# A change to a kernel

A Trainium2 kernel in Tile for eight cores. Each change is traced through the code before it is run; then its result is given, and at the end why.

## The inputs

From the reference program:

~~~python
D_MODEL = 2048
BATCH = 1
SEQ = 256
DEPTH = 1
GRID_W = 64
N_DIFF_HEADS = 8
DIFF_QK_DIM = 64
DIFF_V_DIM = 2 * DIFF_QK_DIM
DIFF_QK_COLS = N_DIFF_HEADS * 2 * DIFF_QK_DIM
DIFF_WIDTH = N_DIFF_HEADS * DIFF_V_DIM
Q_BLOCK = 128
N_NA_HEADS = 8
NA_HEAD_DIM = 128
NA_WIDTH = N_NA_HEADS * NA_HEAD_DIM
NA_KR_MAX = 8
NA_KC = 16
NA_SPAN = 2 * NA_KC
IN_COLS = 2 * DIFF_QK_COLS + DIFF_WIDTH + 3 * NA_WIDTH + 2 * D_MODEL
D_FF = 5632
CONV_W = 3
LN_EPS = 1e-5
RMS_EPS = 1e-5
DEEPNORM_ALPHA = (2.0 * DEPTH) ** 0.25
DEEPNORM_BETA = (8.0 * DEPTH) ** -0.25
kernel_name = "hybrid_diffattn_natten_convffn_deepnorm"
_drawn_inputs = setup_float32
def setup_float32(seed: int = 0) -> dict:
    key = jax.random.key(0)
    ks = jax.random.split(key, 21)
    f32 = jnp.float32
    n = lambda k, shape, s: jax.random.normal(k, shape, f32) * s
    L = DEPTH
    return {
        "x": jax.random.normal(ks[0], (BATCH, SEQ, D_MODEL), f32),
        "w_in": n(ks[1], (L, D_MODEL, IN_COLS), D_MODEL ** -0.5),
        "b_in": n(ks[2], (L, IN_COLS), 0.02),
        "lam_q1": n(ks[3], (L, DIFF_QK_DIM), 0.1),
        "lam_k1": n(ks[4], (L, DIFF_QK_DIM), 0.1),
        "lam_q2": n(ks[5], (L, DIFF_QK_DIM), 0.1),
        "lam_k2": n(ks[6], (L, DIFF_QK_DIM), 0.1),
        "subln_g": 1.0 + n(ks[7], (L, DIFF_V_DIM), 0.02),
        "rpb": n(ks[8], (L, N_NA_HEADS, 2 * NA_KR_MAX - 1, 2 * NA_KC - 1), 0.02),
        "w_branch_a": n(ks[9], (L, DIFF_WIDTH, D_MODEL), DIFF_WIDTH ** -0.5),
        "w_branch_b": n(ks[10], (L, NA_WIDTH, D_MODEL), NA_WIDTH ** -0.5),
        "w_out": n(ks[11], (L, D_MODEL, D_MODEL), DEEPNORM_BETA * D_MODEL ** -0.5),
        "ln1_g": 1.0 + n(ks[12], (L, D_MODEL), 0.02),
        "ln1_b": n(ks[13], (L, D_MODEL), 0.02),
        "w_up": n(ks[14], (L, D_MODEL, 2 * D_FF), D_MODEL ** -0.5),
        "conv_w": n(ks[15], (L, CONV_W, 2 * D_FF), CONV_W ** -0.5),
        "conv_b": n(ks[16], (L, 2 * D_FF), 0.02),
        "w_down": n(ks[17], (L, D_FF, D_MODEL), DEEPNORM_BETA * D_FF ** -0.5),
        "ln2_g": 1.0 + n(ks[18], (L, D_MODEL), 0.02),
        "ln2_b": n(ks[19], (L, D_MODEL), 0.02),
    }
def setup_float32(seed=0):
    import zlib
    import numpy as np
    out = dict(_drawn_inputs(seed))
    spreads = {}
    factors = {'lam_q1': 8.0,
     'lam_k1': 6.632,
     'lam_q2': 34.297,
     'lam_k2': 3.084,
     'subln_g': 8.0,
     'rpb': 64.0,
     'ln1_g': 2.77,
     'conv_b': 6.401,
     'ln2_g': 8.067,
     'ln2_b': 8.287,
     'ln1_b': 6.197}
    for name, (base, spread) in spreads.items():
        noise = np.random.default_rng([zlib.crc32(name.encode()), seed]).standard_normal(out[name].shape)
        drawn = base * np.exp(spread * noise) if base else spread * noise
        out[name] = __import__('jax').numpy.asarray(drawn.astype(out[name].dtype))
    for name, factor in factors.items():
        out[name] = (out[name] * factor).astype(out[name].dtype)
    return out
def setup_inputs():
    return {k: jnp.asarray(v).astype(jnp.bfloat16) for k, v in setup_float32(0).items()}
~~~

## The kernel

This version passes the check below.

~~~python
import contextlib
import math
import ml_dtypes
import numpy as np
import concourse.bass as bass
import concourse.tile as tile
from concourse import mybir
F32 = mybir.dt.float32
BF16 = mybir.dt.bfloat16
ACT = mybir.ActivationFunctionType
ALU = mybir.AluOpType
AX = mybir.AxisListType
ALL = ("core_a", "core_b", "hbm")
ALPHA = 2.0 ** 0.25
LAMBDA_INIT = 0.8 - 0.6 * math.exp(0.0)
EPS = 1e-5
SEGS = ((0, 128), (128, 128))
DEPTH = 3
ENGINES = {
    mybir.EngineType.PE,
    mybir.EngineType.DVE,
    mybir.EngineType.Activation,
    mybir.EngineType.Pool,
    mybir.EngineType.SP,
}
GROUPS = [list(range(8))]
def input_shard_spec():
    return {
        "x": (None, None, ALL),
        "ln1_g": (None, ALL),
        "ln1_b": (None, ALL),
        "w_branch_a": (None, None, ALL),
        "w_branch_b": (None, None, ALL),
        "w_out": (None, None, ALL),
        "w_down": (None, None, ALL),
        "ln2_g": (None, ALL),
        "ln2_b": (None, ALL),
    }
P_SLOPE, P_QSCALE, P_LAM, P_RMS, P_GAIN, P_GAIN1 = 0, 2, 4, 5, 6, 7
def _consts():
    p = np.arange(128)
    ident = np.eye(128)
    q = np.arange(256).reshape(2, 128)
    k = np.arange(256)
    alib = -np.abs(q[:, :, None] - k[None, None, :]).transpose(1, 0, 2).reshape(128, 512)
    c = p % 64
    kc = k % 64
    start = np.clip(c - 8, 0, 48)
    valid = (kc[None, :] >= start[:, None]) & (kc[None, :] < start[:, None] + 16)
    mask = np.where(valid, 0.0, -1e30)
    flip = np.zeros((128, 128))
    for rr in range(2):
        for j in range(64):
            flip[rr * 64 + j, rr * 64 + 63 - j] = 1.0
    tables = np.stack(
        [np.concatenate([alib, 0 * flip], axis=1), np.concatenate([mask, mask, flip], axis=1)]
    )
    par = np.zeros((8, 128, 8))
    for r in range(8):
        kind, i = r % 2, r // 2
        if kind == 0:
            par[r, :, P_SLOPE] = 2.0 ** -(2 * i + 1)
            par[r, :, P_SLOPE + 1] = 2.0 ** -(2 * i + 2)
            par[r, 0:64, P_QSCALE] = 0.125
            par[r, 64:128, P_QSCALE + 1] = 0.125
            par[r, :, P_LAM] = 1.0
            par[r, :, P_RMS] = -0.5
            par[r, :, P_GAIN] = 1.0 - LAMBDA_INIT
        else:
            par[r, :, P_SLOPE : P_SLOPE + 2] = 1.0
            par[r, :, P_QSCALE] = 128.0 ** -0.5
            par[r, :, P_GAIN1] = 1.0
    return ident, tables, par
def kernel(tc: tile.TileContext, ins: dict, outs: list) -> None:
    with tc.manual_schedule(engines=ENGINES):
        _kernel(tc, ins, outs)
def _kernel(tc, ins, outs):
    nc = tc.nc
    out = outs[0]
    PE, V, S, P = nc.tensor, nc.vector, nc.scalar, nc.gpsimd
    def flat(name, offset, ap):
        t = ins[name]
        base = t[tuple(slice(None) for _ in t.shape)]
        return bass.AP(base.tensor, base.offset + offset, ap)
    ident_np, tables_np, par_np = _consts()
    ident_d = nc.inline_tensor(ident_np.astype(ml_dtypes.bfloat16), name="c_ident")
    tables_d = nc.inline_tensor(tables_np.astype(ml_dtypes.bfloat16), name="c_tables")
    par_d = nc.inline_tensor(par_np.astype(np.float32), name="c_par")
    with (
        tc.sbuf_pool(name="sb", bufs=1) as sb,
        tc.psum_pool(name="pp", bufs=8) as pp,
    ):
        early_cm = tc.sbuf_pool(name="early", bufs=1)
        early = early_cm.__enter__()
        def ps(shape, dtype=F32):
            return pp.tile(shape, dtype, tag="ps", name="ps")
        def mm(o, w, r, start, stop):
            PE.matmul(o, w, r, start=start, stop=stop, skip_group_check=True)
        xT = sb.tile([128, 16, 256], BF16, name="xT")
        oh_all = [sb.tile([128, 8, 256], BF16, name=f"oh_all{h}") for h in range(2)]
        y_all = [sb.tile([128, 8, 2, 128], BF16, name=f"y_all{s}") for s in range(2)]
        u_all = sb.tile([128, 2, 8, 2, 129], BF16, name="u_all")
        st_all = sb.tile([8, 2, 256], F32, name="st_all")
        g_all = sb.tile([128, 5, 8, 256], BF16, name="g_all")
        gt_all = sb.tile([128, 4, 256], BF16, name="gt_all")
        s2_all = [sb.tile([128, 8, 6], F32, name=f"s2_all{s}") for s in range(2)]
        o_all = [sb.tile([128, 8, 256], BF16, name=f"o_all{s}") for s in range(2)]
        ident = sb.tile([128, 128], BF16, name="ident")
        xo = sb.tile([128, 2, 256], BF16, name="xo")
        wq = early.tile([128, 16, 256], BF16, name="wq")
        wk_ = early.tile([128, 16, 256], BF16, name="wk_")
        wv = early.tile([128, 16, 256], BF16, name="wv")
        wg = early.tile([128, 2, 16, 256], BF16, name="wg")
        cst = early.tile([128, 640], BF16, name="cst")
        stg = early.tile([8, 128], BF16, name="stg")
        sts = early.tile([5, 128], BF16, name="sts")
        stc = early.tile([128, 128], BF16, name="stc")
        vec = sb.tile([128, 8], F32, name="vec")
        lvec = sb.tile([128, 5], F32, name="lvec")
        cvec = sb.tile([128, 44], F32, name="cvec")
        wa = sb.tile([128, 8, 256], BF16, name="wa")
        wb = sb.tile([128, 8, 256], BF16, name="wb")
        wo = sb.tile([128, 16, 256], BF16, name="wo")
        wu = sb.tile([128, 16, 1408], BF16, name="wu")
        par = sb.tile([128, 8], F32, name="par")
        bv = early.tile([1, 256], BF16, name="bv")
        lamv = early.tile([128, 4, 64], BF16, name="lamv")
        rel = early.tile([128, 2, 2, 256], BF16, name="rel")
        g2 = sb.tile([128, 256], BF16, name="g2")
        b2 = sb.tile([128, 256], BF16, name="b2")
        def mat(name):
            return ins[name][0]
        queue = []
        def load(dst, src, depth=None, after=None):
            i = nc.sync.dma_start(out=dst, in_=src)
            waits = [] if after is None else [after]
            if depth is not None and len(queue) >= depth:
                waits.append(queue[-depth])
            for w in waits:
                tc.add_manual_dep(
                    i.ins, w.ins.name,
                    mybir.DependencyInfo(mybir.DependencyClass.Sync, mybir.DependencyReason.DATA),
                    reason="loads give way to exchanges",
                )
            queue.append(i)
        ones = sb.tile([128, 128], BF16, name="ones")
        onesm = sb.tile([8, 128], F32, name="onesm")
        epst = sb.tile([128, 1], F32, name="epst")
        onet = sb.tile([128, 1], F32, name="onet")
        wmt = early.tile([128, 512], BF16, name="wmt")
        xot = sb.tile([128, 2, 256], BF16, name="xot")
        def body(cc, stack):
            sems = list(cc.sems)
            def bcast(dst, src, pat, **how):
                s = sems.pop(0)
                n = cc.remote_dma_broadcast_einops(dst, src, remote_sem=s, repeat=pat, **how)
                cc.wait_inc(s, n, acquire=[dst])
            nc.sync.dma_start(out=xo[:], in_=ins["x"][0].rearrange("(t p) c -> p t c", p=128))
            S.dma_start(out=ident[:], in_=ident_d[:, :])
            pid = nc.partition_id()
            kind, pair = pid & 1, pid >> 1
            col0 = kind * 3072 + pair * 256
            S.preload_act_table_set("natural_log_exp_and_others")
            P.memset(stc[:], 0.0)
            V.memset(ones[:], 1.0)
            V.memset(onesm[:], 1.0 / 2048.0)
            V.memset(epst[:], EPS)
            V.memset(onet[:], 1.0)
            V.memset(wmt[:], 0.0)
            bi = ins["b_in"]
            w2 = mat("w_in").rearrange("(k p) c -> p k c", p=128)
            def load_qkv(dst, g, ks, after=None):
                for k in ks:
                    load(dst[:, k : k + 4, :], w2[:, k : k + 4, bass.ds(col0 + g * 1024, 256)], after=after)
            def load_gate(g):
                for k in range(0, 16, 4):
                    load(wg[:, g, k : k + 4, :], w2[:, k : k + 4, bass.ds(pid * 256 + 6144 + 2048 * g, 256)])
            load_qkv(wq, 0, (0, 4))
            for g in range(2):
                S.dma_start(
                    out=stg[2 * g : 2 * g + 2, :],
                    in_=bi[0, bass.ds(col0 + g * 1024, 256)].rearrange("(m c) -> m c", c=128),
                )
            for g in range(2):
                S.dma_start(
                    out=stg[4 + 2 * g : 6 + 2 * g, :],
                    in_=bi[0, bass.ds(pid * 256 + 6144 + 2048 * g, 256)].rearrange("(m c) -> m c", c=128),
                )
            S.dma_start(out=par[:], in_=par_d[bass.ds(pid, 1), :, :].rearrange("o p f -> p (o f)"))
            warm = ps([128, 512])
            px = ps([128, 2, 256], BF16)
            for m in range(2):
                for t in range(2):
                    PE.transpose(px[:, m, t * 128 : (t + 1) * 128], xo[:, t, m * 128 : (m + 1) * 128], ident[:])
            V.tensor_copy(xot[:, 0, :], px[:, 0, :])
            xcopy = S.copy(xot[:, 1, :], px[:, 1, :])
            for _ in range(10):
                mm(warm[:], ident[:], wmt[:], True, True)
            for m in range(2):
                bcast(xT[:, m::2, :], xot[:, m, :], "R p t -> S p R t")
            for i, n in enumerate(("lam_q1", "lam_k1", "lam_q2", "lam_k2")):
                P.dma_start(out=lamv[:, i, :], in_=flat(n, 0, [[0, 128], [1, 64]]))
            for h in range(2):
                for t in range(2):
                    for rr in range(2):
                        (P if h == 0 else S).dma_start(
                            out=rel[rr * 64 : (rr + 1) * 64, h, t, :].rearrange("p (r c) -> p r c", r=4),
                            in_=flat(
                                "rpb", pair * 930 + (h * 465 + (7 - 2 * t - rr) * 31 - 48), [[1, 64], [31, 4], [1, 64]]
                            ),
                        )
            P.dma_start(out=sts[0:1, :], in_=ins["subln_g"][0:1, :])
            for j, n in enumerate(("ln1_g", "ln1_b")):
                P.dma_start(out=sts[1 + 2 * j : 3 + 2 * j, :], in_=ins[n][0, :].rearrange("(m c) -> m c", c=128))
            P.dma_start(out=bv[:], in_=bi[0:1, bass.ds(col0 + 2048, 256)])
            for t in range(4):
                src = ins["conv_w"][0, t, :] if t < 3 else ins["conv_b"][0, :]
                src = src.rearrange("(g c) -> g c", c=5632)
                for g in range(2):
                    P.dma_start(
                        out=stc[11 * t + 5 * g : 11 * t + 5 * g + 5, :],
                        in_=src[g, bass.ds(pid * 704, 640)].rearrange("(i c) -> i c", c=128),
                    )
                    P.dma_start(
                        out=stc[11 * t + 10 : 11 * t + 11, 64 * g : 64 * g + 64],
                        in_=src[g : g + 1, bass.ds(pid * 704 + 640, 64)],
                    )
            P.dma_start(out=g2[:], in_=flat("ln2_g", 0, [[0, 128], [1, 256]]))
            P.dma_start(out=b2[:], in_=flat("ln2_b", 0, [[0, 128], [1, 256]]))
            load_qkv(wq, 0, (8, 12), after=xcopy)
            load_qkv(wk_, 1, range(0, 16, 4))
            load(cst[:], tables_d[bass.ds(kind, 1), :, :].rearrange("o p f -> p (o f)"))
            load_qkv(wv, 2, range(0, 16, 4))
            load_gate(0)
            load_gate(1)
            def load_to(dst, n, kk, after=None):
                src = mat(n).rearrange("(k p) c -> p k c", p=128)
                for k in range(0, kk, 4):
                    load(dst[:, k : k + 4], src[:, k : k + 4], DEPTH, after)
            load_to(wa, "w_branch_a", 8)
            load_to(wb, "w_branch_b", 8)
            wup = mat("w_up").rearrange("(k p) (g c) -> p k g c", p=128, c=5632)
            up_parts = {
                "g0": (0, 0, 256, 0, 4), "v0": (1, 0, 256, 768, 4), "vt": (1, 640, 64, 704, 8),
                "g1": (0, 256, 448, 256, 2), "v1": (1, 256, 384, 1024, 2),
            }
            chunks = [(part, k) for part in up_parts for k in range(0, 16, up_parts[part][4])]
            def load_up(n, after, depth=DEPTH):
                for _ in range(min(n, len(chunks))):
                    part, k = chunks.pop(0)
                    g, c0, c1, d0, kk = up_parts[part]
                    load(
                        wu[:, k : k + kk, d0 : d0 + c1], wup[:, k : k + kk, g, bass.ds(pid * 704 + c0, c1)], depth, after
                    )
            tmp_cm = tc.sbuf_pool(name="tmp", bufs=1, reuse_waits="tile")
            tmp = tmp_cm.__enter__()
            def v1(r):
                return vec[:, r : r + 1]
            def qk_mm(pq, w, order):
                for k in order:
                    for h in range(2):
                        mm(pq[:, h, :], w[:, k, h * 128 : (h + 1) * 128], xT[:, k, :], k == 0 and h == 0, k == 15)
            pq = ps([128, 2, 256])
            qk_mm(pq, wq, (0, 2, 4, 6, 1, 3, 5, 7, *range(8, 16)))
            pvec = ps([128, 8], BF16)
            PE.transpose(pvec[:], stg[:], ident[0:8, 0:8])
            V.tensor_copy(vec[:], pvec[:])
            qz = tmp.tile([128, 2, 2, 256], BF16, name="qz")
            bq1 = tmp.tile([128, 2], F32, name="bq1")
            V.tensor_scalar(bq1[:], vec[:, 0:2], par[:, P_QSCALE + 1 : P_QSCALE + 2], None, ALU.mult)
            for h in range(2):
                V.tensor_scalar(qz[:, h, 0, :], pq[:, h, :], v1(h), par[:, P_QSCALE : P_QSCALE + 1], ALU.add, ALU.mult)
            for h in range(2):
                S.activation(
                    qz[:, h, 1, :], pq[:, h, :], ACT.Identity, bias=bq1[:, h : h + 1],
                    scale=par[:, P_QSCALE + 1 : P_QSCALE + 2],
                )
            slid = tmp.tile([128, 2, 128], BF16, name="slid")
            for h in range(2):
                V.tensor_scalar(slid[:, h, :], ident[:], par[:, P_SLOPE + h : P_SLOPE + h + 1], None, ALU.mult)
            lprod = tmp.tile([128, 2, 64], F32, name="lprod")
            V.tensor_tensor(lprod[:], lamv[:, 0::2, :], lamv[:, 1::2, :], ALU.mult)
            ldot = tmp.tile([128, 2], F32, name="ldot")
            V.tensor_reduce(ldot[:], lprod[:], AX.X, ALU.add)
            lexp = tmp.tile([128, 2], F32, name="lexp")
            S.activation(lexp[:], ldot[:], ACT.Exp)
            nlam = tmp.tile([128, 1], F32, name="nlam")
            V.tensor_scalar(nlam[:], lexp[:, 1:2], lexp[:, 0:1], -LAMBDA_INIT, ALU.subtract, ALU.add)
            V.tensor_tensor(nlam[:], nlam[:], par[:, P_LAM : P_LAM + 1], ALU.mult)
            pk = ps([128, 2, 256])
            qk_mm(pk, wk_, range(16))
            kk_ = [tmp.tile([128, 256], BF16, name=f"kk{h}") for h in range(2)]
            S.activation(kk_[0][:], pk[:, 0, :], ACT.Identity, bias=v1(2))
            V.tensor_scalar(kk_[1][:], pk[:, 1, :], v1(3), None, ALU.add)
            am = [tmp.tile([128, 2, 256], BF16, name=f"am{h}") for h in range(2)]
            held = []
            def normalise(h, t, sm, pe):
                rc = tmp.tile([128, 2], F32, name="rc", bufs=2)
                V.reciprocal(rc[:], sm[:])
                V.tensor_scalar(pe[:, 1, :], pe[:, 1, :], rc[:, 1:2], nlam[:], ALU.mult, ALU.mult)
                V.scalar_tensor_tensor(am[h][:, t, :], pe[:, 0, :], rc[:, 0:1], pe[:, 1, :], ALU.mult, ALU.add)
            for h in range(2):
                for t in range(2):
                    sc = ps([128, 2, 256])
                    mm(
                        sc[:], slid[:, h, :],
                        cst[:, t * 256 : (t + 1) * 256].unsqueeze(1).broadcast_to((128, 2, 256)), True, False,
                    )
                    mm(sc[:, 0, :], cst[:, 512:640], rel[:, h, t, :], False, False)
                    for j in range(2):
                        mm(sc[:, j, :], qz[:, h, j, t * 128 : (t + 1) * 128], kk_[h][:], False, True)
                    nm = tmp.tile([128, 2], F32, name="nm", bufs=4)
                    V.tensor_reduce(nm[:], sc[:], AX.X, ALU.max, negate=True)
                    sm = tmp.tile([128, 2], F32, name="sm", bufs=4)
                    pe = tmp.tile([128, 2, 256], F32, tag="pe", name="pe", bufs=4)
                    for j in range(2):
                        S.activation(
                            pe[:, j, :], sc[:, j, :], ACT.Exp, bias=nm[:, j : j + 1], accum_out=sm[:, j : j + 1]
                        )
                    held.append((h, t, sm, pe))
            for args in held:
                normalise(*args)
            vt = [tmp.tile([128, 256], BF16, name=f"vt{t}") for t in range(2)]
            def value_mm(t):
                pv = ps([128, 256])
                for k in range(16):
                    mm(pv[:], xT[:, k, t * 128 : (t + 1) * 128], wv[:, k, :], k == 0, False)
                mm(pv[:], ones[0:1, :], bv[:], False, True)
                S.copy(vt[t][:], pv[:])
            value_mm(0)
            pg = {}
            sig = [sb.tile([128, 4, 128], F32, name=f"sig{s}") for s in range(2)]
            def gate_mm(g, s, k0, k1):
                if k0 == 0:
                    pg[g, s] = ps([128, 2, 128])
                for k in range(k0, k1):
                    for m in range(2):
                        mm(
                            pg[g, s][:, m, :], wg[:, g, k, m * 128 : (m + 1) * 128],
                            xT[:, k, s * 128 : (s + 1) * 128], k == 0 and m == 0, k == 15,
                        )
            def sigmoid(g, s):
                zt = tmp.tile([128, 2, 128], F32, name="zt", bufs=2)
                for m in range(2):
                    V.tensor_scalar(zt[:, m, :], pg[g, s][:, m, :], v1(4 + 2 * g + m), -80.0, ALU.add, ALU.max)
                d = sig[s][:, 2 * g : 2 * g + 2, :]
                S.activation(d, zt[:], ACT.Exp, scale=-1.0)
                S.activation(d, d, ACT.Ln, bias=onet[:])
                S.activation(d, d, ACT.Exp, scale=-1.0)
            po = [None, None]
            osq = tmp.tile([128, 2, 256], BF16, name="osq")
            orl = tmp.tile([128, 2, 256], F32, name="orl")
            oh = sb.tile([128, 2, 256], BF16, name="oh")
            def turn(h):
                pt = ps([128, 2, 256], BF16)
                for kt in range(2):
                    for t in range(2):
                        PE.transpose(
                            pt[:, kt, t * 128 : (t + 1) * 128], am[h][:, t, kt * 128 : (kt + 1) * 128], ident[:]
                        )
                aT = tmp.tile([128, 2, 256], BF16, name=f"aT{h}")
                V.tensor_copy(aT[:], pt[:])
                return aT
            def weigh(h, aT):
                po[h] = ps([128, 256])
                for kt in range(2):
                    mm(po[h][:], vt[kt][:, h * 128 : (h + 1) * 128], aT[:, kt, :], kt == 0, kt == 1)
                S.activation(osq[:, h, :], po[h][:], ACT.Square)
            def rms(h):
                pss = ps([128, 256])
                mm(pss[:], ones[:], osq[:, h, :], True, True)
                S.activation(orl[:, h, :], pss[:], ACT.Ln, bias=epst[:], scale=1.0 / 128.0)
                S.activation(orl[:, h, :], orl[:, h, :], ACT.Exp, scale=par[:, P_RMS : P_RMS + 1])
                i = V.scalar_tensor_tensor(oh[:, h, :], po[h][:], sgl[:], orl[:, h, :], ALU.mult, ALU.mult)
                bcast(oh_all[h][:], oh[:, h, :], "R p f -> S p R f")
                return i
            aT0 = turn(0)
            value_mm(1)
            aT1 = turn(1)
            weigh(0, aT0)
            gate_mm(0, 0, 0, 4)
            weigh(1, aT1)
            pl = ps([128, 5], BF16)
            PE.transpose(pl[:], sts[:], ident[0:5, 0:5])
            V.tensor_copy(lvec[:], pl[:])
            sgl = sb.tile([128, 1], F32, name="sgl")
            V.tensor_scalar(sgl[:], lvec[:, 0:1], par[:, P_GAIN : P_GAIN + 1], par[:, P_GAIN1 : P_GAIN1 + 1], ALU.mult, ALU.add)
            gate_mm(0, 0, 4, 8)
            rms(0)
            gate_mm(0, 0, 8, 16)
            mark = rms(1)
            load_to(wo, "w_out", 16, mark)
            load_up(1, mark)
            gate_mm(1, 0, 0, 16)
            sigmoid(0, 0)
            gate_mm(0, 1, 0, 16)
            sigmoid(1, 0)
            sigmoid(0, 1)
            pxm = ps([128, 256])
            for k in range(2):
                mm(pxm[:], ones[:], xT[:, k, :], k == 0, k == 1)
            xa = sb.tile([128, 2, 256], F32, name="xa")
            pab = [ps([128, 2, 2, 128]) for _ in range(2)]
            def branch_mm(s, h):
                for m in range(2):
                    for j in range(2):
                        w = (wa, wb)[j]
                        for i in range(4):
                            mm(
                                pab[s][:, m, j, :], w[:, 2 * i + h, m * 128 : (m + 1) * 128],
                                oh_all[h][:, 2 * i + j, s * 128 : (s + 1) * 128],
                                (h, j, m, i) == (0, 0, 0, 0), h == 1 and i == 3,
                            )
            def branch_out(s):
                ysend = sb.tile([128, 2, 128], BF16, name=f"ysend{s}")
                yt = tmp.tile([128, 2, 2, 128], F32, tag="pe", name="yt", bufs=4)
                sg = sig[s][:].rearrange("p (j m) f -> p m j f", m=2)
                for m in range(2):
                    V.tensor_tensor(yt[:, m], pab[s][:, m], sg[:, m], ALU.mult)
                    i = V.tensor_tensor(ysend[:, m], yt[:, m, 0], yt[:, m, 1], ALU.add)
                bcast(y_all[s][:], ysend[:], "R p m f -> S p R m f")
                return i
            branch_mm(0, 0)
            branch_mm(0, 1)
            load_up(3, branch_out(0))
            for m in range(2):
                V.scalar_tensor_tensor(xa[:, m, :], pxm[:], -1.0 / 256.0, xot[:, m, :], ALU.mult, ALU.add)
            gate_mm(1, 1, 0, 16)
            sigmoid(1, 1)
            branch_mm(1, 0)
            branch_mm(1, 1)
            load_up(1, branch_out(1))
            pcv = ps([128, 128], BF16)
            PE.transpose(pcv[:], stc[:], ident[:])
            V.tensor_copy(cvec[:], pcv[:, 0:44])
            tmp_cm.__exit__(None, None, None)
            early_cm.__exit__(None, None, None)
            late = stack.enter_context(tc.sbuf_pool(name="late", bufs=1, reuse_waits="tile"))
            wk = stack.enter_context(tc.sbuf_pool(name="wk", bufs=2, reuse_waits="tile"))
            wd = late.tile([128, 8, 5, 256], BF16, name="wd")
            wdt = late.tile([128, 4, 256], BF16, name="wdt")
            u = late.tile([128, 2, 256], F32, name="u")
            stsend = sb.tile([1, 2, 256], F32, name="stsend")
            uqs = []
            for s, (t0, n) in enumerate(SEGS):
                usend = late.tile([128, 2, 129], BF16, name=f"usend{s}")
                uq = late.tile([128, 2, 2, n], BF16, name=f"uq{s}")
                V.tensor_copy(usend[:, :, 128:129], lvec[:, 1 + 2 * s : 3 + 2 * s].unsqueeze(2))
                ph = ps([128, 2, 128])
                for m in range(2):
                    for k in range(16):
                        mm(ph[:, m, :], wo[:, k, m * 128 : (m + 1) * 128], y_all[s][:, k // 2, k % 2, :], k == 0, k == 15)
                us = u[:, :, t0 : t0 + n]
                V.scalar_tensor_tensor(us, xa[:, :, t0 : t0 + n], ALPHA, ph[:], ALU.mult, ALU.add)
                V.tensor_scalar(usend[:, 0, 0:n], u[:, 0, t0 : t0 + n], lvec[:, 1:2], None, ALU.mult)
                mark = S.activation(usend[:, 1, 0:n], u[:, 1, t0 : t0 + n], ACT.Copy, scale=lvec[:, 2:3])
                bcast(u_all[:, s], usend[:], "R p m f -> S p R m f")
                if s == 0:
                    load_up(2, mark)
                V.tensor_copy(uq[:, 0], us)
                S.activation(uq[:, 1], us, ACT.Square)
                uqs.append(uq)
            def stats(s):
                pst = ps([1, 2, 128])
                for m in range(2):
                    mm(pst[:], ones[:, 0:1], uqs[s][:, :, m, :], m == 0, m == 1)
                return V.tensor_copy(stsend[:, :, s * 128 : s * 128 + 128], pst[:])
            stats(0)
            def load_down():
                for i in (0, 1, 5, 2, 3, 4):
                    if i == 5:
                        for q in range(4):
                            load(
                                wdt[:, q, :],
                                flat("w_down", (640 + 16 * q) * 256, [[704 * 256, 8], [256, 16], [1, 256]]), 6,
                            )
                        continue
                    for r in (0, 4):
                        load(
                            wd[:, r : r + 4, i, :],
                            flat("w_down", (r * 704 + i * 128) * 256, [[256, 128], [704 * 256, 4], [1, 256]]), 6,
                        )
            def wcol(m):
                return 640 if m == 10 else m * 128 if m < 5 else 128 + m * 128
            def up_mm(pu, m, s):
                c = wcol(m)
                for k in range(16):
                    rhs = u_all[:, :, k // 2, k % 2, :] if s is None else u_all[:, s, k // 2, k % 2, :]
                    o = pu[:] if s is None else pu[:, s, :]
                    mm(o, wu[:, k, c : c + 128], rhs, k == 0, k == 15)
            order = [0, 5, 1, 6, 10, 2, 7, 3, 8, 4, 9]
            NF = 3
            pus = [ps([128, 2, 129]) for _ in range(NF)]
            for i in range(NF):
                up_mm(pus[i], order[i], 0)
                if i == 0:
                    mark = stats(1)
                    load_up(99, mark, 5)
                    load_down()
                    bcast(st_all[:], stsend[:], "R p j f -> S (R p) j f")
            up_mm(pus[0], order[0], 1)
            pmv = ps([128, 2, 256])
            mm(pmv[:], onesm[:], st_all[:], True, True)
            nmean = late.tile([128, 256], F32, name="nmean")
            V.tensor_scalar(nmean[:], pmv[:, 0, :], -1.0, None, ALU.mult)
            msq = late.tile([128, 256], F32, name="msq")
            S.activation(msq[:], pmv[:, 0, :], ACT.Square)
            rstd = late.tile([128, 256], F32, name="rstd")
            V.tensor_tensor(rstd[:], pmv[:, 1, :], msq[:], ALU.subtract)
            S.activation(rstd[:], rstd[:], ACT.Ln, bias=epst[:])
            S.activation(rstd[:], rstd[:], ACT.Exp, scale=-0.5)
            ag = late.tile([128, 4], F32, name="ag")
            P.tensor_scalar(ag[:], lvec[:, 1:5], ALPHA, None, ALU.mult)
            cs = late.tile([128, 11], F32, name="cs")
            P.tensor_tensor(cs[:], cvec[:, 0:11], cvec[:, 11:22], ALU.add)
            P.tensor_tensor(cs[:], cs[:], cvec[:, 22:33], ALU.add)
            r2 = rstd[:].rearrange("p (s t) -> p s t", s=2)
            nm2 = nmean[:].rearrange("p (s t) -> p s t", s=2)
            glu, todo = {}, []
            x1t = late.tile([128, 2, 256], F32, name="x1t")
            x1a = late.tile([128, 2, 256], BF16, name="x1a")
            def folded(m, pu):
                c12 = wk.tile([128, 2], F32, name="c12", bufs=3)
                S.copy(c12[:], pu[:, :, 128])
                cbx = wk.tile([128, 1], F32, name="cbx", bufs=3)
                S.activation(
                    cbx[:], c12[:, 1:2], ACT.Identity, bias=cvec[:, 33 + m : 34 + m], scale=cs[:, m : m + 1]
                )
                hb = wk.tile([128, 258], F32, name="hb", bufs=3)
                S.mul(hb[:, 0:258:257], c12[:, 1:2].broadcast_to((128, 2)), -1.0)
                return m, pu, c12, cbx, hb
            def shifted(m, pu, c12, cbx, hb):
                hin = hb[:, 1:257]
                V.scalar_tensor_tensor(
                    hin.rearrange("p (s t) -> p s t", s=2), nm2, c12[:, 0:1], pu[:, :, 0:128], ALU.mult, ALU.add
                )
                P.tensor_tensor(hin, hin, rstd[:], ALU.mult)
                cx = wk.tile([128, 256], F32, name="cx")
                S.activation(cx[:], hin, ACT.Identity, bias=cbx[:], scale=cvec[:, 11 + m : 12 + m])
                return m, hb, cx
            def gated(m, hb, cx):
                V.scalar_tensor_tensor(cx[:], hb[:, 0:256], cvec[:, m : m + 1], cx[:], ALU.mult, ALU.add)
                cv = wk.tile([128, 256], BF16, name="cv")
                V.scalar_tensor_tensor(cv[:], hb[:, 2:258], cvec[:, 22 + m : 23 + m], cx[:], ALU.mult, ALU.add)
                if m == 10:
                    gl = wk.tile([64, 256], BF16, name="glt", bufs=1)
                    S.activation(gl[:], cv[0:64, :], ACT.Gelu)
                    vv = wk.tile([64, 256], BF16, name="vvt", bufs=1)
                    V.tensor_copy(vv[:], cv[64:128, :])
                    def tail():
                        gts = late.tile([64, 256], BF16, name="gts")
                        V.tensor_tensor(gts[:], gl[:], vv[:], ALU.mult)
                        bcast(gt_all[:], gts[:], "R (q a) f -> S (R a) q f", sizes={"a": 16})
                    todo.append(tail)
                elif m < 5:
                    gl = wk.tile([128, 256], BF16, name="gl", bufs=4)
                    S.activation(gl[:], cv[:], ACT.Gelu)
                    glu[m] = gl
                else:
                    i = m - 5
                    gs = late.tile([128, 256], BF16, name=f"gs{i}")
                    V.tensor_tensor(gs[:], glu[i][:], cv[:], ALU.mult)
                    bcast(g_all[:, i], gs[:], "R p f -> S p R f")
            def step(idx, m):
                if idx < NF:
                    pu = pus[idx]
                    if idx > 0:
                        up_mm(pu, m, 1)
                else:
                    pu = ps([128, 2, 129])
                    up_mm(pu, m, None)
                return folded(m, pu)
            NT = len(order)
            fold, held = step(0, order[0]), None
            S.preload_act_table(ACT.Gelu)
            for idx in range(NT):
                cur = fold
                if idx + 1 < NT:
                    fold = step(idx + 1, order[idx + 1])
                nxt = shifted(*cur)
                while todo:
                    todo.pop(0)()
                if held is not None:
                    gated(*held)
                held = nxt
                if idx in (3, 4, 5, 6):
                    m = (idx - 3) // 2
                    if idx % 2:
                        P.tensor_tensor(x1t[:, m, :], u[:, m, :], nmean[:], ALU.add)
                    else:
                        P.tensor_tensor(x1t[:, m, :], x1t[:, m, :], rstd[:], ALU.mult)
                if idx == 8:
                    for m in range(2):
                        S.activation(
                            x1a[:, m, :], x1t[:, m, :], ACT.Identity, bias=ag[:, 2 + m : 3 + m], scale=ag[:, m : m + 1]
                        )
            gated(*held)
            S.preload_act_table_set("natural_log_exp_and_others")
            pd = [ps([128, 256]) for _ in range(2)]
            def down_mm(s, i):
                t0 = s * 128
                if i == 5:
                    for q in range(4):
                        mm(pd[s][:], gt_all[:, q, t0 : t0 + 128], wdt[:, q, :], False, False)
                else:
                    for r in range(8):
                        mm(pd[s][:], g_all[:, i, r, t0 : t0 + 128], wd[:, r, i, :], i == 0 and r == 0, i == 4 and r == 7)
            for i in (0, 1, 5):
                for s in range(2):
                    down_mm(s, i)
            for s in range(2):
                for m in range(2):
                    mm(pd[s][:, m * 128 : (m + 1) * 128], x1a[:, m, s * 128 : (s + 1) * 128], ident[:], False, False)
            gp, rs2, nmr, mv = [], [], [], []
            for s in range(2):
                for i in (2, 3, 4):
                    down_mm(s, i)
            def spread(s):
                s2 = late.tile([128, 6], F32, name=f"s2send{s}")
                V.bn_stats(s2[:], pd[s][:])
                bcast(s2_all[s][:], s2[:], "R p f -> S p R f")
                gpt = late.tile([128, 256], F32, name=f"gpt{s}")
                V.tensor_tensor(gpt[:], pd[s][:], g2[:], ALU.mult)
                return gpt
            def finish(s, gpt):
                mv = sb.tile([128, 2], F32, name=f"mv{s}")
                V.bn_aggr(mv[:], s2_all[s][:])
                rs = sb.tile([128, 1], F32, name=f"rs2{s}")
                S.activation(rs[:], mv[:, 1:2], ACT.Ln, bias=epst[:])
                S.activation(rs[:], rs[:], ACT.Exp, scale=-0.5)
                nb = sb.tile([128, 1], F32, name=f"nb{s}")
                V.tensor_scalar(nb[:], mv[:, 0:1], rs[:], -1.0, ALU.mult, ALU.mult)
                tt = wk.tile([128, 256], F32, name="tt")
                V.scalar_tensor_tensor(tt[:], g2[:], nb[:], b2[:], ALU.mult, ALU.add)
                osend = late.tile([128, 256], BF16, name=f"osend{s}")
                return osend, V.scalar_tensor_tensor(osend[:], gpt[:], rs[:], tt[:], ALU.mult, ALU.add)
            def store(s):
                return nc.sync.dma_start(
                    out=out[0, s * 128 : (s + 1) * 128, :], in_=o_all[s][:].rearrange("p r f -> p (r f)")
                )
            o0, _ = finish(0, spread(0))
            p1 = spread(1)
            bcast(o_all[0][:], o0[:], "R p f -> S p R f")
            o1, last = finish(1, p1)
            bcast(o_all[1][:], o1[:], "R p f -> S p R f")
            tc.add_manual_dep(
                store(0).ins, last.ins.name,
                mybir.DependencyInfo(mybir.DependencyClass.Sync, mybir.DependencyReason.DATA),
                reason="the last exchange goes first",
            )
            store(1)
        shared = [xT, *oh_all, *y_all, u_all, st_all, g_all, gt_all, *s2_all, *o_all]
        with (
            tc.collective(replica_groups=GROUPS, shared_outs=[t[:] for t in shared], sems=20) as cc,
            contextlib.ExitStack() as stack,
        ):
            body(cc, stack)
~~~

## The check

Each version is built for the chip and then run in the instruction-level simulator with its race detector on. The run must end, and the outputs must be finite and agree with the reference within bounds. A version can fail by a data race, a semaphore race, a deadlock, NaN or inf, wrong values, a read of memory that it has not written, or a refusal by the build. The simulator fills memory that was never written with NaN and refuses most reads of bytes that still belong to an earlier tile. Tile gives a tile its slot at its first write; tiles of one tag take their slots in the order in which the code first writes them, while other ready work may be reordered; a deadlock over slots is found when the kernel is built. The race detector takes semaphore waits and drains, with what follows from them, as order. Queue order serves between TensorE's matmuls and transposes, except in the row-tile case below; on another engine it does not order a compute instruction's write after an earlier compute instruction's read, whatever the distance. It also counts as data races, when nothing orders them, two engines on one PSUM bank and 32-partition quadrant, reads included; two matmuls from different row tiles of one tiling mode into one bank and quadrant; and two Pool instructions in which different Q7 cores both read or both write the same 16 partitions, the cores being counted from each operand's start partition. A wait on an engine's compute instruction covers its earlier compute instructions. Most reads of SBUF or PSUM bytes last written under another tensor's name are refused, padding included.

## Change 1, to the kernel above

~~~diff
--- before.py
+++ after.py
@@ -26,7 +26,6 @@
 GROUPS = [list(range(8))]
 def input_shard_spec():
     return {
-        "x": (None, None, ALL),
         "ln1_g": (None, ALL),
         "ln1_b": (None, ALL),
         "w_branch_a": (None, None, ALL),
@@ -106,7 +105,6 @@
         s2_all = [sb.tile([128, 8, 6], F32, name=f"s2_all{s}") for s in range(2)]
         o_all = [sb.tile([128, 8, 256], BF16, name=f"o_all{s}") for s in range(2)]
         ident = sb.tile([128, 128], BF16, name="ident")
-        xo = sb.tile([128, 2, 256], BF16, name="xo")
         wq = early.tile([128, 16, 256], BF16, name="wq")
         wk_ = early.tile([128, 16, 256], BF16, name="wk_")
         wv = early.tile([128, 16, 256], BF16, name="wv")
@@ -155,7 +153,12 @@
                 s = sems.pop(0)
                 n = cc.remote_dma_broadcast_einops(dst, src, remote_sem=s, repeat=pat, **how)
                 cc.wait_inc(s, n, acquire=[dst])
-            nc.sync.dma_start(out=xo[:], in_=ins["x"][0].rearrange("(t p) c -> p t c", p=128))
+            xf = wg[:, 0].rearrange("p k c -> p (k c)").rearrange("p (t c) -> p t c", t=2)
+            x2 = ins["x"][0].rearrange("(t p) c -> p t c", p=128)
+            def load_x(c):
+                nc.sync.dma_start(out=xf[:, :, c * 512 : (c + 1) * 512], in_=x2[:, :, c * 512 : (c + 1) * 512])
+            load_x(0)
+            load_x(1)
             S.dma_start(out=ident[:], in_=ident_d[:, :])
             pid = nc.partition_id()
             kind, pair = pid & 1, pid >> 1
@@ -175,7 +178,11 @@
             def load_gate(g):
                 for k in range(0, 16, 4):
                     load(wg[:, g, k : k + 4, :], w2[:, k : k + 4, bass.ds(pid * 256 + 6144 + 2048 * g, 256)])
-            load_qkv(wq, 0, (0, 4))
+            load_qkv(wq, 0, (0,))
+            load_x(2)
+            load_qkv(wq, 0, (4,))
+            load_x(3)
+            load_qkv(wq, 0, (8, 12))
             for g in range(2):
                 S.dma_start(
                     out=stg[2 * g : 2 * g + 2, :],
@@ -188,16 +195,18 @@
                 )
             S.dma_start(out=par[:], in_=par_d[bass.ds(pid, 1), :, :].rearrange("o p f -> p (o f)"))
             warm = ps([128, 512])
-            px = ps([128, 2, 256], BF16)
-            for m in range(2):
-                for t in range(2):
-                    PE.transpose(px[:, m, t * 128 : (t + 1) * 128], xo[:, t, m * 128 : (m + 1) * 128], ident[:])
-            V.tensor_copy(xot[:, 0, :], px[:, 0, :])
-            xcopy = S.copy(xot[:, 1, :], px[:, 1, :])
-            for _ in range(10):
+            for _ in range(4):
                 mm(warm[:], ident[:], wmt[:], True, True)
-            for m in range(2):
-                bcast(xT[:, m::2, :], xot[:, m, :], "R p t -> S p R t")
+            def turn_x(c):
+                for half in range(2):
+                    px = ps([128, 2, 256], BF16)
+                    k0 = 4 * c + 2 * half
+                    for k in range(2):
+                        for t in range(2):
+                            PE.transpose(
+                                px[:, k, t * 128 : (t + 1) * 128], xf[:, t, (k0 + k) * 128 : (k0 + k + 1) * 128], ident[:]
+                            )
+                    (V.tensor_copy, S.copy)[half](xT[:, k0 : k0 + 2, :], px[:])
             for i, n in enumerate(("lam_q1", "lam_k1", "lam_q2", "lam_k2")):
                 P.dma_start(out=lamv[:, i, :], in_=flat(n, 0, [[0, 128], [1, 64]]))
             for h in range(2):
@@ -227,18 +236,19 @@
                     )
             P.dma_start(out=g2[:], in_=flat("ln2_g", 0, [[0, 128], [1, 256]]))
             P.dma_start(out=b2[:], in_=flat("ln2_b", 0, [[0, 128], [1, 256]]))
-            load_qkv(wq, 0, (8, 12), after=xcopy)
             load_qkv(wk_, 1, range(0, 16, 4))
             load(cst[:], tables_d[bass.ds(kind, 1), :, :].rearrange("o p f -> p (o f)"))
             load_qkv(wv, 2, range(0, 16, 4))
             load_gate(0)
             load_gate(1)
-            def load_to(dst, n, kk, after=None):
+            nc.sync.dma_start(out=xot[:], in_=xT[:, bass.ds(pid * 2, 2), :])
+            def load_to(dst, n, ks, after=None):
                 src = mat(n).rearrange("(k p) c -> p k c", p=128)
-                for k in range(0, kk, 4):
+                for k in ks:
                     load(dst[:, k : k + 4], src[:, k : k + 4], DEPTH, after)
-            load_to(wa, "w_branch_a", 8)
-            load_to(wb, "w_branch_b", 8)
+            load_to(wa, "w_branch_a", (0, 4))
+            load_to(wb, "w_branch_b", (0, 4))
+            load_to(wo, "w_out", (0,))
             wup = mat("w_up").rearrange("(k p) (g c) -> p k g c", p=128, c=5632)
             up_parts = {
                 "g0": (0, 0, 256, 0, 4), "v0": (1, 0, 256, 768, 4), "vt": (1, 640, 64, 704, 8),
@@ -261,7 +271,12 @@
                     for h in range(2):
                         mm(pq[:, h, :], w[:, k, h * 128 : (h + 1) * 128], xT[:, k, :], k == 0 and h == 0, k == 15)
             pq = ps([128, 2, 256])
-            qk_mm(pq, wq, (0, 2, 4, 6, 1, 3, 5, 7, *range(8, 16)))
+            turn_x(0)
+            turn_x(1)
+            for c in range(4):
+                qk_mm(pq, wq, range(4 * c, 4 * c + 4))
+                if c < 2:
+                    turn_x(c + 2)
             pvec = ps([128, 8], BF16)
             PE.transpose(pvec[:], stg[:], ident[0:8, 0:8])
             V.tensor_copy(vec[:], pvec[:])
@@ -366,36 +381,40 @@
                 for kt in range(2):
                     mm(po[h][:], vt[kt][:, h * 128 : (h + 1) * 128], aT[:, kt, :], kt == 0, kt == 1)
                 S.activation(osq[:, h, :], po[h][:], ACT.Square)
-            def rms(h):
-                pss = ps([128, 256])
-                mm(pss[:], ones[:], osq[:, h, :], True, True)
-                S.activation(orl[:, h, :], pss[:], ACT.Ln, bias=epst[:], scale=1.0 / 128.0)
-                S.activation(orl[:, h, :], orl[:, h, :], ACT.Exp, scale=par[:, P_RMS : P_RMS + 1])
-                i = V.scalar_tensor_tensor(oh[:, h, :], po[h][:], sgl[:], orl[:, h, :], ALU.mult, ALU.mult)
-                bcast(oh_all[h][:], oh[:, h, :], "R p f -> S p R f")
+            def rms_mm(h):
+                mm(pss[:, h, :], ones[:], osq[:, h, :], True, True)
+            def rms():
+                S.activation(orl[:], pss[:], ACT.Ln, bias=epst[:], scale=1.0 / 128.0)
+                S.activation(orl[:], orl[:], ACT.Exp, scale=par[:, P_RMS : P_RMS + 1])
+                for h in range(2):
+                    i = V.scalar_tensor_tensor(oh[:, h, :], po[h][:], sgl[:], orl[:, h, :], ALU.mult, ALU.mult)
+                    bcast(oh_all[h][:], oh[:, h, :], "R p f -> S p R f")
                 return i
             aT0 = turn(0)
             value_mm(1)
             aT1 = turn(1)
             weigh(0, aT0)
-            gate_mm(0, 0, 0, 4)
+            gate_mm(0, 0, 0, 2)
             weigh(1, aT1)
             pl = ps([128, 5], BF16)
             PE.transpose(pl[:], sts[:], ident[0:5, 0:5])
             V.tensor_copy(lvec[:], pl[:])
             sgl = sb.tile([128, 1], F32, name="sgl")
             V.tensor_scalar(sgl[:], lvec[:, 0:1], par[:, P_GAIN : P_GAIN + 1], par[:, P_GAIN1 : P_GAIN1 + 1], ALU.mult, ALU.add)
-            gate_mm(0, 0, 4, 8)
-            rms(0)
-            gate_mm(0, 0, 8, 16)
-            mark = rms(1)
-            load_to(wo, "w_out", 16, mark)
-            load_up(1, mark)
+            pss = ps([128, 2, 256])
+            rms_mm(0)
+            gate_mm(0, 0, 2, 6)
+            rms_mm(1)
+            mark = rms()
+            load_to(wo, "w_out", (4, 8, 12), mark)
+            load_up(3, mark)
+            gate_mm(0, 0, 6, 16)
             gate_mm(1, 0, 0, 16)
             sigmoid(0, 0)
             gate_mm(0, 1, 0, 16)
             sigmoid(1, 0)
             sigmoid(0, 1)
+            gate_mm(1, 1, 0, 10)
             pxm = ps([128, 256])
             for k in range(2):
                 mm(pxm[:], ones[:], xT[:, k, :], k == 0, k == 1)
@@ -425,7 +444,7 @@
             load_up(3, branch_out(0))
             for m in range(2):
                 V.scalar_tensor_tensor(xa[:, m, :], pxm[:], -1.0 / 256.0, xot[:, m, :], ALU.mult, ALU.add)
-            gate_mm(1, 1, 0, 16)
+            gate_mm(1, 1, 10, 16)
             sigmoid(1, 1)
             branch_mm(1, 0)
             branch_mm(1, 1)
@@ -488,7 +507,7 @@
                     rhs = u_all[:, :, k // 2, k % 2, :] if s is None else u_all[:, s, k // 2, k % 2, :]
                     o = pu[:] if s is None else pu[:, s, :]
                     mm(o, wu[:, k, c : c + 128], rhs, k == 0, k == 15)
-            order = [0, 5, 1, 6, 10, 2, 7, 3, 8, 4, 9]
+            order = [0, 1, 5, 6, 10, 2, 7, 3, 8, 4, 9]
             NF = 3
             pus = [ps([128, 2, 129]) for _ in range(NF)]
             for i in range(NF):
@@ -649,7 +668,7 @@
                 reason="the last exchange goes first",
             )
             store(1)
-        shared = [xT, *oh_all, *y_all, u_all, st_all, g_all, gt_all, *s2_all, *o_all]
+        shared = [*oh_all, *y_all, u_all, st_all, g_all, gt_all, *s2_all, *o_all]
         with (
             tc.collective(replica_groups=GROUPS, shared_outs=[t[:] for t in shared], sems=20) as cc,
             contextlib.ExitStack() as stack,
~~~

### Trace

1. The diff, hunk by hunk.
   - `input_shard_spec`: `x` is now whole on each core, 256 x 2048.
   - Tile `xo` is removed, 1024 bytes per partition.
   - `xf` is a view of `wg[:, 0]`; `load_x(0)` and `load_x(1)` write its columns 0..1023.
   - `load_x(2)` and `load_x(3)` are mixed with the four `wq` loads, which no longer wait on `xcopy`.
   - The `px` block, `xcopy` and the two `xT` broadcasts go; `turn_x(c)` is defined, and the warm-up matmuls drop to 4.
   - A DMA fills `xot` from `xT[:, bass.ds(pid * 2, 2), :]`; `load_to` takes a list, and `wo` k=0 loads early.
   - `turn_x` calls are placed around `qk_mm`.
   - `rms` is split, with one `pss` bank for both heads; gate matmuls move.
   - `order` becomes 0, 1, 5, 6, ...; `xT` leaves `shared_outs`.

2. The view `xf`. `wg[:, 0]` has 16 x 256 = 4096 BF16 elements per partition, and `xf` is 2 x 2048 = 4096. The shape is right. `load_x(c)` writes columns 512c..512c+511 for both token halves, so c = 0..3 covers all of it. The name that writes is `wg`, and the later transposes read through the same tile, so no foreign name is involved.

3. Who else writes `wg[:, 0]`, and when in code order? `load_gate(0)` writes `wg[:, 0, k : k + 4, :]` for k = 0, 4, 8, 12, which is every byte of `xf`. It is called right after the `wv` loads. `turn_x` is only defined before that point; its first call, `turn_x(0)`, stands after `pq = ps([128, 2, 256])`, beyond the definition of `load_up` and the opening of `tmp`. The traced order is therefore x loads, gate loads, transposes.
   Tile derives dependencies from the traced accesses. The gate loads are writes after writes on the x bytes, and the transposes are reads after the gate loads. The transposes would take gate weights from `w_in` in place of x: at c = 0, k = 0, t = 0, `xf[:, 0, 0:128]` holds part of the k = 0 gate row block. Even alone, this is finite and wrong.

4. The new DMA `nc.sync.dma_start(out=xot[:], in_=xT[:, bass.ds(pid * 2, 2), :])`. Who writes `xT` before it? In the old code the two broadcasts did, and `cc.wait_inc(s, n, acquire=[dst])` closed them; both are gone. The only remaining writer is `(V.tensor_copy, S.copy)[half](xT[:, k0 : k0 + 2, :], px[:])` inside `turn_x`, called only later.
   When the DMA is traced, `xT` has no writer at all, on any core: core 0 asks for blocks 0..1, core 3 for 6..7, core 7 for 14..15. No recorded write exists for it to wait on, so the later copies become writes after this read.

5. Could a reordering save that read? The dependency recorded is read before write, so the copies into `xT` must follow the DMA. No manual dependency is attached to it: the line is a bare `nc.sync.dma_start`, without `load(..., after=...)`. `xT` also gets its slot only at its first write, which lies after this read. So the read meets bytes that no instruction wrote, on any schedule. This one is certain.

6. What would follow if it ran? `xot` would hold the NaN fill; `xa` is formed from `xot` and feeds `u`, then the output. NaN is a consequence; the unwritten read precedes it.

7. Semaphores. Broadcasts now: 2 oh, 2 y, 2 u, 1 st, 5 g, 1 gt, 2 s2, 2 o = 17, from a list of 20. The old count was 19. No shortage.

8. PSUM slots. `warm`, four `px`, `pq`, two `px` make 8; the last two `px` reuse the slots of `warm` and the first `px`, whose accessors have been issued earlier. `pq` is first written after `turn_x(1)`. Nothing cyclic appears.
   Later: pt0, pv1, pt1, po0, pg00, po1, pl, pss, pg10, pg01, pg11, pxm, pab0. po0's slot is free after `rms()` and pg00's after `sigmoid(0, 0)`, so `pxm` and `pab0` find slots. Both releases stand earlier in code.

9. `pss` with two `start=True` matmuls in one bank. The second clears bits, not data, as the Trainium skill states under PSUM, and each group is a single matmul on its own 256 columns. Head 0's sums survive. `rms()` reads after both.

10. `qk_mm` is called in four pieces. The start flag holds only at `k == 0 and h == 0`, first trip, and the stop flag at k = 15, last trip. Transposes between them go to other banks, so `pq`'s bits stay.

11. `gate_mm(1, 1, 0, 10)` then `(10, 16)`: `pg[1, 1]` is allocated at k0 = 0, and the second call continues it. `gate_mm(0, 0, ...)` covers 0..2, 2..6, 6..16. No k is lost.

12. `order`: m = 5 needs `glu[0]` and m = 6 needs `glu[1]`; both are made earlier, and `gl` has 4 buffers. `g0` supplies columns 0..255 of `wu` for m = 0 and 1.

13. Weighing. Two faults come from one cause: the SP-side lines stand above the `turn_x` calls. The overwritten x would yield wrong values. The `xot` load reads `xT` before any write, needs no compute to reach it, and is certain on every schedule. A builder check could complain of the same read first, but its nature is a read of never-written memory. The forecast is a failure by that read.

Verdict before the run: it reads memory that it has not written, or goes out of bounds (chance of passing: 3 in 100).

### Result

The version read memory that it had not written, or went out of bounds.

~~~text
concourse.bass_interp.WorkerFailure: Worker process crashed during simulation: 1 (exit code 1), 2 (exit code 1), 3 (exit code 1), 4 (exit code 1), 5 (exit code 1), 6 (exit code 1), 7 (exit code 1), 8 (exit code 1)
Worker 1 raised RuntimeError: Attempt to read data for sbuf tensor xT_105 (id: 6) accessed memory that's uninitialized
(The other workers' errors are in this exception's `raised`, and on stderr.)
~~~

## Trying a fix

Steps 4 and 5 found the read: Worker 1's uninitialized `xT_105` is the source of the `xot` load. Step 3 found the same slip in `load_gate(0)`, which overwrites `xf`. Both must follow `turn_x(3)`; moving the later loads too keeps the sync queue's order.

~~~diff
--- before.py
+++ after.py
@@ -240,14 +240,8 @@
             load(cst[:], tables_d[bass.ds(kind, 1), :, :].rearrange("o p f -> p (o f)"))
             load_qkv(wv, 2, range(0, 16, 4))
-            load_gate(0)
-            load_gate(1)
-            nc.sync.dma_start(out=xot[:], in_=xT[:, bass.ds(pid * 2, 2), :])
             def load_to(dst, n, ks, after=None):
                 src = mat(n).rearrange("(k p) c -> p k c", p=128)
                 for k in ks:
                     load(dst[:, k : k + 4], src[:, k : k + 4], DEPTH, after)
-            load_to(wa, "w_branch_a", (0, 4))
-            load_to(wb, "w_branch_b", (0, 4))
-            load_to(wo, "w_out", (0,))
             wup = mat("w_up").rearrange("(k p) (g c) -> p k g c", p=128, c=5632)
             up_parts = {
@@ -278,4 +272,10 @@
                 if c < 2:
                     turn_x(c + 2)
+            load_gate(0)
+            load_gate(1)
+            nc.sync.dma_start(out=xot[:], in_=xT[:, bass.ds(pid * 2, 2), :])
+            load_to(wa, "w_branch_a", (0, 4))
+            load_to(wb, "w_branch_b", (0, 4))
+            load_to(wo, "w_out", (0,))
             pvec = ps([128, 8], BF16)
             PE.transpose(pvec[:], stg[:], ident[0:8, 0:8])
~~~

All sixteen blocks of `xT` are now written before `xot` is loaded, and the gate loads become writes after the transposes' reads. The x and `wq` loads that the transposes and the `qk_mm` pieces between them need stand ahead of the gate loads on the sync queue, so no cycle arises with the waiting sync queue. No tile or PSUM allocation is added. The remaining risk is a second fault hidden behind the first, such as in the moved gate matmuls or the exchanges; a pass is likely. Chance of passing: 86 in 100.

The patched version passed the check.

The run confirms that the reordered version passes the check; it was not run on a chip. The patch cures both faults, since every `turn_x` call now precedes the `xot` load and `load_gate(0)`. It gives up issuing `load_gate(1)` and the `wa`, `wb` and `wo` loads ahead of the transposes, though none of them touches x. They could stay higher, at the cost of the old queue order. No run tested a hunk alone.

## Why change 1 failed

Among the accesses to one SBUF tile, a read waits only for writes traced before it, and a write only for earlier accesses. The rule comes from Tile's tracking of the traced accesses. Before the change, two broadcasts with `acquire=[dst]` filled `xT`, `xot` came from copies of `px`, and `load_gate(0)` stood in the same place safely because x lay in `xo`. A chip would be harmed: `xot` would take whatever SBUF held and feed `xa`.

The trace in hindsight. The forecast was right. Steps 4 and 5 decided it. Step 1 is loose: of the four `wq` loads only those of k = 8 and 12 had waited on `xcopy`. The recounts hold: 17 broadcasts against 19 before, and eight PSUM slots filled by `warm`, four `px`, `pq` and two `px`.

The second fault, found in step 3, is real in the code but not shown by the failing run, since the simulator stopped at the other. The NaN of step 6 was not reached either. The patched version keeps the code that steps 7 to 12 weigh, and its pass settles the check's view of it.

To carry over. When a buffer's producer changes, for instance from an exchange to compute written in a function, check where each call that fills the buffer stands against every access that reads the buffer or overwrites its staging bytes: Tile orders by the traced sequence, not by where the function is defined.
